# A change to a kernel

A Trainium2 kernel in raw Bass. Each change is traced through the code before it is run; then its result is given, and at the end why.

## The inputs

From the reference program:

~~~python
D_MODEL = 1024
BATCH = 1
SEQ = 256
DEPTH = 1
MOBA_HEAD_DIM = 64
MOBA_HEADS = (D_MODEL // 2) // MOBA_HEAD_DIM
MOBA_WIDTH = MOBA_HEADS * MOBA_HEAD_DIM
MOBA_BLOCK = 256
MOBA_TOPK = 3
Q_BLOCK = 128
GLA_HEADS = 4
GLA_VAL_DIM = (D_MODEL // 2) // GLA_HEADS
GLA_KEY_DIM = GLA_VAL_DIM // 2
GLA_VWIDTH = GLA_HEADS * GLA_VAL_DIM
GLA_KWIDTH = GLA_HEADS * GLA_KEY_DIM
GLA_GATE_RANK = 16
GLA_GATE_TAU = 16.0
GLA_CHUNK = 64
MIX_WIDTH = MOBA_WIDTH + GLA_VWIDTH
IN_COLS = 3 * MOBA_WIDTH + 2 * GLA_KWIDTH + 2 * GLA_VWIDTH + GLA_GATE_RANK
D_FF = 256 * ((8 * D_MODEL // 3 + 255) // 256)
CONV_WIDTH = 3
ROPE_THETA = 10000.0
EPS = 1e-6
MIX_WIDTH_2 = 256
CONV_K = 3
GMLP_GROUPS = 4
GMLP_CHUNK = 128
HEAD_DIM = 64
SB_HEADS = MIX_WIDTH_2 // HEAD_DIM
FOX_HEADS = MIX_WIDTH_2 // HEAD_DIM
N_BRANCH = 4
FFN_HIDDEN = -(-8 * D_MODEL // (3 * 256)) * 256
N_IN = sum(IN_SPLIT_SIZES)
_drawn_inputs = setup_inputs
def setup_inputs(seed=0):
    out = dict(first_inputs(seed))
    for name, value in second_inputs(seed + 1).items():
        if name != "x":
            out[name + "_2"] = value
    return out
def setup_inputs(seed=0):
    import zlib
    import numpy as np
    out = dict(_drawn_inputs(seed))
    spreads = {}
    factors = {'gla_norm_g': 4.744,
     'ffn_norm_g': 3.013,
     'conv_b': 3.082,
     'gmlp_ln_g_2': 5.066,
     'gmlp_ln_b_2': 22.05,
     'fox_q_norm_g_2': 7.994,
     'fox_k_norm_g_2': 8.0,
     'b_spatial_2': 2.783,
     'norm_ffn_g_2': 2.798}
    for name, (base, spread) in spreads.items():
        noise = np.random.default_rng([zlib.crc32(name.encode()), seed]).standard_normal(out[name].shape)
        drawn = base * np.exp(spread * noise) if base else spread * noise
        out[name] = __import__('jax').numpy.asarray(drawn.astype(out[name].dtype))
    for name, factor in factors.items():
        out[name] = (out[name] * factor).astype(out[name].dtype)
    return out
~~~

## The kernel

This version passes the check below. Parts that the changes do not touch are left out, as marked.

~~~python
from contextlib import ExitStack
import numpy as np
import concourse.bass as bass
from concourse import mybir
ALU = mybir.AluOpType
ACT = mybir.ActivationFunctionType
F32 = mybir.dt.float32
F32R = mybir.dt.float32r
AX_X = mybir.AxisListType.X
P = 128
T = 256
TT = T // P
D = 1024
KT = D // P
EPS = 1e-6
NEG = -1e30
HD = 64
SCALE = HD ** -0.5
MOBA_W = 512
MOBA_H = MOBA_W // HD
GLA_H, GLA_K, GLA_V = 4, 64, 128
GLA_KW, GLA_VW, GATE_RANK, GATE_TAU = GLA_H * GLA_K, GLA_H * GLA_V, 16, 16.0
D_FF = 2816
MIX2 = 256
FOX_H = 4
N_BRANCH = 4
SLAB_W = 256
SLAB = KT * SLAB_W
FF = D_FF // SLAB_W
# ... lines 30 to 36 stand in the diff
EARLY = [f"e{n}_{m}" for n in range(2) for m in range(4)]
FFN_ORDER = (["g0", "v0"] + [n for f in range(1, FF - 2) for n in (f"g{f}", f"v{f}", f"d{f - 1}")]
             + [f"{x}{f}" for f in (FF - 2, FF - 1) for x in "gv"] + [f"d{f}" for f in range(FF - 3, FF)])
WARM = 12
TILED = {1: [("ffn1", "g0")], 3: [("ffn2", "g0")]}
FFN_PAIRS = (FF - 3) // 2 - 1
MERGE = [x for m in range(4) for x in ([f"l2_{m}", f"l3_{m}", f"m{m}"] + ([f"o{m - 1}"] if m else []))] + ["o3"]
STREAM = ([("in1", n) for n in IN1] + [("out1", n) for n in OUT1] + [("ffn1", n) for n in FFN_ORDER]
          + [("in2", n) for n in IN2] + [("in2", n) for n in EARLY]
          + [("mix2", n) for n in MERGE] + [("ffn2", n) for n in FFN_ORDER])
NS = len(STREAM)
AT = {key: i for i, key in enumerate(STREAM)}
GLA_LEVELS = [0, 128, 64, 32, 16, 8, 4, 2, 1]
LEVEL_SLAB = {n: max(2, i + 1) for i, n in enumerate(GLA_LEVELS)}
MASKED_LEVELS = [n for n in GLA_LEVELS if n != 128]
LATER_ALONE = 8
C_ID, C_EPS, C_MHALF = 0, 128, 129
C_FIRST = 132
C_NEG, C_ROT, C_COS, C_SIN = (C_FIRST + n for n in (0, 128, 256, 512))
C_LEV = C_FIRST + 768
# ... lines 57 to 63 left out
V_LAY = {}
# ... lines 65 to 74 left out
def build(nc, x_in, slabs_in, vec_in, cst_in, out):
    with ExitStack() as ctx:
# ... lines 77 to 80 left out
        raw = sb("raw", [P, RAW, SLAB])
        hiw = sb("hiw", [P, SPLIT, SLAB], F32R)
        low = sb("low", [P, SPLIT, SLAB], F32R)
        xx = sb("xx", [P, KT, 2, T], F32R)
        xhi, xlo = xx[:, :, 0, :], xx[:, :, 1, :]
        yhi = sb("yhi", [P, KT, T], F32R)
        ylo = sb("ylo", [P, KT, T], F32R)
        h = sb("h", [P, TT, D])
# ... lines 89 to 128 left out
        def s(name):
            if name not in S:
                S[name] = sem(name)
            return S[name]
        raw_full = [sem(f"raw_full{i}") for i in range(RAW)]
        hi_made = sem("hi_made")
        lo_made = sem("lo_made")
# ... lines 136 to 158 left out
        def tenant(name, bank, gives_back=1):
# ... lines 160 to 162 left out
        def bank(name):
            return ps[:, lease[name][0], :]
        def full(name):
            return bank_full[lease[name][0]], lease[name][1]
        def fills(name):
            return bank_full[lease[name][0]], 1
        def frees(name):
            return bank_free[lease[name][0]], 1
        def given_back(name):
            b, _, before, gives_back = lease[name]
            return bank_free[b], before + gives_back
# ... lines 174 to 176 left out
        def take_bank(pe, name):
            b, _, n, _ = lease[name]
            if n:
                pe.wait_ge(bank_free[b], n)
# ... lines 181 to 184 left out
        for i, n in enumerate(IN1):
# ... lines 186 to 202 left out
        for tt in range(TT):
# ... lines 204 to 232 left out
        for i, n in enumerate(EARLY):
# ... lines 234 to 246 left out
        for tt in range(TT):
# ... lines 248 to 255 left out
        def hidden_full(k, f, j, i=None):
            b, use, per_pair = hidden_at(k, f, j)
            n = ffn_lease[k][b][0] + use + 1
            return bank_full[4 + b], n if i is None else n + i * per_pair
        def hidden_free(k, f, j, i=None, done=True):
            b, use, per_pair = hidden_at(k, f, j)
            n = ffn_lease[k][b][1] + (use + done) * FREE[k]
            return bank_free[4 + b], n if i is None else n + i * per_pair * FREE[k]
        def ffn_splits(k, f):
            b = AT[(k, "g0")]
            if f == 0:
                return [b + 3], [], [b + 4], []
            if f == FF - 1:
                return [], [], [b + 3 * FF - 1], [b + 3 * FF] if b + 3 * FF < NS else []
            n = b + 5 + 3 * (f - 1)
            return [n], [n + 1], [n + 2], []
        down_used = {"ffn1": sem("down_used1"), "ffn2": sem("down_used2")}
        proj_used = {"out1": sem("proj_used1"), "mix2": sem("proj_used2")}
        def consumed(n, i=None):
            stage, name = STREAM[n]
# ... lines 276 to 281 stand in the diff
                    return down_used[stage], f + 1 if i is None else f + 1 + 2 * i
                return hidden_full(stage, f, "gv".index(name[0]), i)
            if stage == "out1":
                return proj_used[stage], OUT1.index(name) + 1
            if stage == "mix2" and name[0] == "o":
                return proj_used[stage], int(name[1:]) + 1
            if stage == "mix2" and name[0] == "m":
                return full(f"br{name[1:]}_3")
            if name in EARLY or stage == "mix2":
                return full(f"{name}_1")
            return full(name)
        def piece(at, *shape):
            n = int(np.prod(shape))
            assert at + n <= arena_w, (at, shape)
            v = arena[:, at:at + n]
            if len(shape) == 1:
                return v
            names = "abcd"[:len(shape)]
            return v.rearrange(f"p ({' '.join(names)}) -> p {' '.join(names)}", **dict(zip(names, shape)))
        fg2, junk_two = piece(10240, D), piece(11264, D // 2)
        squared = piece(2048, TT, 2, D // 2)
        junk_whole = piece(2560, D)
        gains, gain = piece(12288, KT, P), st[:, 0:KT]
        hn = [piece(at, TT, D) for at in (12288, 0, 12288, 12288)]
        rows_of = {1: [piece(7680, TT, 256)], 3: [piece(7680, TT, 256)]}
# ... lines 307 to 311 left out
        gv = piece(6912, TT, 2, 256)
        grT = piece(7936, GLA_H, T)
        Adiag = piece(8960, 2, 4, P)
        Aoff = piece(9984, 2, 2, P)
        qpre, mrot = [piece(10496, 2, T), piece(14592, 2, T)], piece(11008, 2, T)
# ... lines 317 to 319 left out
        mv = piece(13568, TT, 2, 256)
# ... lines 321 to 336 left out
        sv = piece(8192, TT, 256)
        fqp, fkp = piece(5632, FOX_H, T), piece(9216, FOX_H, T)
        fv = piece(10240, TT, 256)
        fz = piece(10752, T)
        uT, vt = piece(11264, 2, T), piece(11776, TT, 256)
        vn = piece(12288, TT, 256)
# ... lines 343 to 360 left out
            return full(f"mo{hh // 2}" if hh < 8 else f"fo{(hh - 8) // 2}")
        def column_half(t, c):
            return t.rearrange("p (k c) -> p k c", k=KT)[:, :, c * P:(c + 1) * P]
        def level_halves(t, i):
            L = GLA_LEVELS[1 + i]
            v = t.rearrange("p a b -> p (a b)").rearrange("p (n l) -> p n l", n=2 * T // (2 * L))
            return v[:, :, 0:L], v[:, :, L:2 * L]
        def halves(ap):
            return ap.rearrange("p (a b) -> p a b", b=128)[:, 0:3:2, :]
        block = ctx.enter_context(nc.Block())
        @block.sync
        def _(sp):
            for tt in range(TT):
                sp.dma_start(h[:, tt, :], x_in[tt * P:(tt + 1) * P, :]).then_inc(s(f"x{tt}_in"), 16)
            sp.dma_start(cst[:, 0:C_FIRST], cst_in[:, 0:C_FIRST]).then_inc(s("cst_first_in"), 16)
            sp.dma_start(vec[:, 0:V_FIRST], vec_in[:, 0:V_FIRST]).then_inc(s("vec_first_in"), 16)
            sp.dma_start(raw[:, 0, :], slabs_in[0]).then_inc(raw_full[0], 16)
            for j in range(1, RAW):
                sp.dma_start(raw[:, j, :], slabs_in[j]).then_inc(raw_full[j], 16)
# ... lines 380 to 386 stand in the diff
                    rope_i = ROPED.index(IN1[n - 5])
                    sp.wait_ge(*given_back(IN1[n - 5]))
                    if rope_i >= 2:
                        sp.wait_ge(s("roped"), rope_i - 1)
                    for b in range(4):
                        sp.dma_start(qswap[rope_i % 2][32 * (b ^ 1):32 * (b ^ 1) + 32], qpre[rope_i % 2][32 * b:32 * b + 32])\
                          .then_inc(s(f"swapped{rope_i}"), 16)
            with sp.Fori(4, NS // RAW) as i:
                for j in range(RAW):
                    sp.wait_ge(lo_made, i * RAW + (j + 1 - RAW))
                    sp.dma_start(raw[:, j, :], slabs_in[i * RAW + j]).then_inc(raw_full[j], 16)
            for n in range(NS // RAW * RAW, NS):
                sp.wait_ge(lo_made, n - RAW + 1)
                sp.dma_start(raw[:, n % RAW, :], slabs_in[n]).then_inc(raw_full[n % RAW], 16)
            sp.wait_ge(s("h_made"), 14)
            sp.dma_start(out[0:P, :], h[:, 0, :]).then_inc(s("out_sent"), 16)
            sp.wait_ge(s("h_made"), 15)
            sp.dma_start(out[P:T, 0:D // 2], h[:, 1, 0:D // 2]).then_inc(s("out_sent"), 16)
            sp.wait_ge(s("h_made"), 16)
            sp.dma_start(out[P:T, D // 2:], h[:, 1, D // 2:]).then_inc(s("out_sent"), 16)
            sp.wait_ge(s("out_sent"), 16 * (TT + 1))
        @block.gpsimd
        def _(pool):
# ... lines 410 to 417 left out
            def residual_roots():
                for tt in range(TT):
# ... lines 420 to 434 left out
            pool.wait_ge(*given_back("gk"))
            pool.wait_ge(s("gates_summed"), 1)
            for i, L in enumerate(GLA_LEVELS[1:]):
# ... lines 438 to 447 left out
            for tt in range(TT):
# ... lines 449 to 456 left out
            for tt in range(TT):
# ... lines 458 to 460 left out
            for j, dst in enumerate((fqp, fkp)):
# ... lines 462 to 466 left out
            for tt in range(TT):
                inverse_roots(3, tt)
        @block.scalar
        def _(act):
            me = Chain("act_step")
            def rnd(n, i=None):
                act.wait_ge(raw_full[n % RAW], 16 * (n // RAW + 1) if i is None else 16 * (n // RAW + 1) + i * 32)
                if n >= SPLIT:
                    act.wait_ge(*consumed(n - SPLIT, i))
                act.activation(hiw[:, n % SPLIT, :], raw[:, n % RAW, :], ACT.Copy).then_inc(hi_made, 1)
# ... lines 477 to 493 left out
            def first_turned():
                for kt in range(KT):
                    act.wait_ge(*full(f"n0_{kt // 2}"))
                    act.activation(xhi[:, kt, :], bank(f"n0_{kt // 2}")[:, kt % 2 * T:(kt % 2 + 1) * T], ACT.Copy,
# ... lines 498 to 506 left out
            def tile_turned(n, tt):
                for kt in range(KT):
# ... lines 509 to 511 left out
                    act.activation(xhi[:, kt, tt * P:(tt + 1) * P], bank(name)[:, k * P:(k + 1) * P], ACT.Copy,
# ... lines 513 to 517 left out
            def evacuate(name, dst, func=ACT.Copy, scale=1.0):
                act.wait_ge(*full(name))
                src = bank(name)
                if len(dst.shape) == 3:
                    src = src.rearrange("p (a b) -> p a b", a=dst.shape[1])
                return act.activation(dst, src, func, scale=scale).then_inc(*frees(name))
# ... lines 524 to 531 left out
            act.wait_ge(raw_full[0], 16)
            for c in range(2):
                act.activation(column_half(hiw[:, 0, :], c), column_half(raw[:, 0, :], c), ACT.Copy)\
# ... lines 535 to 539 left out
            evacuate("gq", gqT, scale=SCALE)
# ... lines 541 to 549 left out
            evacuate("gk", gkT)
# ... lines 551 to 566 left out
                act.activation(pex[hh % 2][:, 128:384], bank(f"{pre}{hh % 8}")[:, 128:384], ACT.Exp, scale=SCALE,
                               bias=st[:, c + 1:c + 2], accum_out=st[:, c + 3:c + 4])\
                   .then_inc(*frees(f"{pre}{hh % 8}"))
            def turned_name(hh):
                return f"mt{hh}" if hh < 8 else f"ft{hh - 8}"
            def turned_probs(hh, pt):
                name = turned_name(hh)
                act.wait_ge(*full(name))
                if hh % 8 >= 2:
                    act.wait_ge(*pv_done(hh - 2))
                act.activation(pt[hh % 2], bank(name)[:, 0:384], ACT.Copy).then_inc(*frees(name))
            def head_out(name, chunk):
                act.wait_ge(*full(name))
                act.activation(yhi[:, chunk, :], bank(name)[:, 0:T], ACT.Copy).then_inc(s("head_hi"), 1)
            def gla_norm(j):
                act.wait_ge(*full(f"gs{j}"))
                act.activation(orr[j], bank(f"gs{j}").rearrange("p (a b) -> p a b", a=2), ACT.Ln,
                               scale=1.0 / GLA_V, bias=eps).then_inc(*frees(f"gs{j}"))
                act.wait_ge(*given_back(f"gs{j}"))
                act.activation(orr[j], orr[j], ACT.Exp, scale=-0.5).then_inc(s("o_rstd"), 1)
# ... lines 587 to 594 stand in the diff
            decay(1)
            for k in range(2, 12):
                name = IN1[k]
                if name in ROPED:
# ... lines 599 to 605 stand in the diff
                        act.activation(osq[j], bank(f"go{j}").rearrange("p (a b) -> p a b", a=2),
                                       ACT.Square).then_inc(s("o_sq"), 1)
                        evacuate(f"go{j}", og[j])
                if k < 11:
                    rnd(k + 3)
                if k == 2:
                    diag01()
                if 2 <= k <= 7:
                    decay(k)
                if k == 11:
                    for j in range(2):
                        gla_norm(j)
                if k >= 6:
                    turned_probs(k - 6, pt1)
                if k >= 5:
                    softmax_head(k - 5, "ms", pex1)
                if k in (8, 10):
                    head_out(f"mo{(k - 8) // 2}", (k - 8) // 2)
            act.wait_ge(*given_back("gr1"))
            tables("silu_and_others")
            act.activation(grT, grT, ACT.Silu).then_inc(s("silu_gates"), 1)
# ... lines 627 to 636 left out
            first_ffn = AT[("ffn1", "g0")]
# ... lines 638 to 640 left out
            for tt in range(TT):
# ... lines 642 to 732 left out
            b2 = AT[("in2", IN2[0])]
# ... lines 734 to 762 left out
            def fox_norms():
                for j, n in enumerate(("fqs", "fks")):
# ... lines 765 to 775 left out
            for k in range(19):
                if k < 11 and IN2[k] in ("sq", "sk", "sv", "fv", "cc", "u", "v"):
                    evacuate(IN2[k], {"sq": sqT, "sk": skT, "sv": sv, "fv": fv, "cc": cc, "u": uT, "v": vt}[IN2[k]])
# ... lines 779 to 807 left out
                if k == 15:
# ... lines 809 to 811 left out
                    for tt in range(TT):
# ... lines 813 to 815 left out
            base = AT[("mix2", "l2_0")]
# ... lines 817 to 823 left out
            for m in range(4):
# ... lines 825 to 828 left out
                for j in range(2):
                    rnd_to(AT[("mix2", f"l{2 + j}_{m}")] + 3)
# ... lines 831 to 833 left out
                rnd_to(AT[("mix2", f"m{m}")] + 3)
# ... lines 835 to 838 left out
                if m:
                    rnd_to(AT[("mix2", f"o{m - 1}")] + 3)
            rnd_to(AT[("ffn2", "g0")] + 1)
            square(3, 0, 0)
            for tt in range(TT):
# ... lines 844 to 846 left out
            rnd_to(AT[("ffn2", "g0")] + 2)
# ... lines 848 to 850 left out
        def _(dve):
            me = Chain("dve_step")
            def res(n, i=None):
                dve.wait_ge(hi_made, n + 1 if i is None else n + 1 + 6 * i)
                dve.tensor_tensor(low[:, n % SPLIT, :], raw[:, n % RAW, :], hiw[:, n % SPLIT, :].bitcast(F32),
                                  ALU.subtract).then_inc(lo_made, 1)
            def first_rows():
                dve.wait_ge(s("x1_in"), 16)
                half = h[:, 1, D // 2:]
                dve.tensor_tensor_reduce(junk_dve, half, half, 1.0 / D, EPS, ALU.mult, ALU.add,
                                         stat(0, 2)).then_inc(s("ssq1_made"), 1)
                for tt in range(TT):
                    dve.wait_ge(s("rstd_made"), tt + 1)
                    for nh in range(2):
                        cols = slice(nh * 512, (nh + 1) * 512)
                        dve.tensor_scalar(hn[0][:, tt, cols], h[:, tt, cols], norm_scale(0, tt), None, ALU.mult)\
                           .then_inc(s("rows_scaled"), 1)
            def first_turned():
                for kt in range(KT):
                    dve.wait_ge(s("xhi_made"), (kt | 1) + 1)
                    dve.scalar_tensor_tensor(
                        out=xlo[:, kt, :], in0=bank(f"n0_{kt // 2}")[:, kt % 2 * T:(kt % 2 + 1) * T],
                        scalar=V("ng0")[:, kt:kt + 1], in1=xhi[:, kt, :].bitcast(F32), op0=ALU.mult,
# ... lines 874 to 879 left out
            def half_sum(n):
                dve.wait_ge(s("h_made"), 4 * (n - 1) + 2)
                dve.wait_ge(s("eps_added"), 1 if n == 1 else 2)
                half = h[:, 0, D // 2:]
                dve.tensor_tensor_reduce(junk_dve, half, half, 1.0 / D, stat(n, 2), ALU.mult, ALU.add,
# ... lines 885 to 906 left out
            def tile_turned(n, tt, kts):
                for kt in kts:
# ... lines 909 to 911 left out
                    t_ = slice(tt * P, (tt + 1) * P)
                    dve.scalar_tensor_tensor(
                        out=xlo[:, kt, t_], in0=bank(name)[:, k * P:(k + 1) * P],
                        scalar=V(f"ng{n}")[:, kt:kt + 1], in1=xhi[:, kt, t_].bitcast(F32), op0=ALU.mult,
# ... lines 916 to 948 left out
            for (dst, src), (hi, _) in zip(small_parts(sml), small_parts(smh)):
                dve.tensor_tensor(dst, src, hi.bitcast(F32), ALU.subtract).then_inc(s("small_lo"), 1)
            first_turned()
            dve.wait_ge(s("half_hi"), 1)
            dve.tensor_tensor(column_half(low[:, 0, :], 0), column_half(raw[:, 0, :], 0),
                              column_half(hiw[:, 0, :], 0).bitcast(F32), ALU.subtract).then_inc(s("half_lo"), 1)
            dve.wait_ge(hi_made, 1)
            dve.tensor_tensor(column_half(low[:, 0, :], 1), column_half(raw[:, 0, :], 1),
                              column_half(hiw[:, 0, :], 1).bitcast(F32), ALU.subtract).then_inc(lo_made, 1)
# ... lines 958 to 970 left out
            def level_scores(L):
                n = MASKED_LEVELS.index(L)
# ... lines 973 to 990 left out
            def rope(i, name, dst):
                dve.wait_ge(*given_back(name))
                me.step(dve, dve.tensor_tensor(dst, qpre[i % 2], C(C_COS, T).unsqueeze(1).broadcast_to([P, 2, T]), ALU.mult))
# ... lines 994 to 1024 left out
            def gla_gated(j):
                dve.wait_ge(s("silu_gates"), 1)
                for c in range(2):
                    hh = 2 * j + c
                    ins = dve.scalar_tensor_tensor(out=orr[j][:, c, :], in0=orr[j][:, c, :],
                                                   scalar=V("glag")[:, hh:hh + 1], in1=grT[:, hh, :], op0=ALU.mult,
# ... lines 1031 to 1036 left out
            for k in range(1, 12):
# ... lines 1038 to 1046 left out
                for i, n in enumerate(ROPED):
                    if IN1.index(n) + 1 == k:
# ... lines 1049 to 1072 left out
            first_ffn = AT[("ffn1", "g0")]
# ... lines 1074 to 1190 left out
            b2 = AT[("in2", IN2[0])]
            weighted_norm((down_used["ffn1"], FF), b2 + 1)
            res(b2 + 2)
            for tt in range(TT):
# ... lines 1195 to 1219 left out
            def fox_normed(j):
# ... lines 1221 to 1223 left out
                for par in range(2):
                    r = slice(64 * par, 64 * par + 64)
# ... lines 1226 to 1248 left out
            def layer_norm_sums():
                dve.wait_ge(s("v_gelu"), 2)
                me.step(dve, dve.tensor_scalar(st[:, 28:30], st[:, 42:44], -1.0 / MIX2, None, ALU.mult))
                for tt in range(TT):
                    ins = dve.tensor_scalar(vn[:, tt, :], vt[:, tt, :], st[:, 28 + tt:29 + tt], None, ALU.add)
                me.step(dve, ins)
                for tt in range(TT):
# ... lines 1256 to 1258 left out
            def layer_norm():
                dve.wait_ge(s("v_rstd"), 1)
                for tt in range(TT):
# ... lines 1262 to 1329 left out
            for m in range(4):
                for j in range(2):
                    for c in range(2):
                        gate_sum(f"l{2 + j}_{m}", c, sgl[m % 2][:, j, c * T:(c + 1) * T])
                    res_to(AT[("mix2", f"l{2 + j}_{m}")] + 3)
                for n in range(N_BRANCH):
                    if n == N_BRANCH - 1:
                        res_to(AT[("mix2", f"m{m}")] + 2)
# ... lines 1338 to 1358 left out
                res_to(AT[("mix2", f"m{m}")] + 3)
                if m:
                    res_to(AT[("mix2", f"o{m - 1}")] + (3 if m < 3 else 2))
            norm(3, (proj_used["mix2"], 4))
            res_to(AT[("ffn2", "g0")] + 2)
# ... lines 1364 to 1367 left out
        def _(pe):
# ... lines 1369 to 1371 left out
            def first_turn():
                for q in range(4):
                    take_bank(pe, f"n0_{q}")
                keep_clock("n0_3", WARM)
                pe.wait_ge(s("cst_first_in"), 16)
                for tt in range(TT):
                    for kt in range(KT):
# ... lines 1379 to 1382 left out
                        if tt == TT - 1 and kt % 2:
                            mm.then_inc(*fills(f"n0_{kt // 2}"))
            def turn_tile(n, tt):
                for kt in range(KT):
                    name, k = turned_at(n, tt, kt)
                    if k == 0:
                        take_bank(pe, name)
# ... lines 1390 to 1392 left out
                    if kt == KT - 1 or turned_at(n, tt, kt + 1)[1] == 0:
                        mm.then_inc(*fills(name))
            def tile_slab(norm, i, tt, middle=None):
                name, n = f"rows{norm}_{i}_{tt}", AT[TILED[norm][i]]
                hi, lo = slab_views(n, KT)
                t_ = slice(tt * P, (tt + 1) * P)
                take_bank(pe, name)
                o = bank(name)[:, 0:256]
                pe.wait_ge(lo_made, n + 1)
                for kt in range(KT):
                    if kt % 2 == 0:
                        pe.wait_ge(s("xhi_made"), KT + 16 * (norm - 1) + 8 * tt + kt + 2)
                    pe.matmul(o, xhi[:, kt, t_], hi[:, kt, :], start=kt == 0, stop=False)
                    pe.matmul(o, xhi[:, kt, t_], lo[:, kt, :], start=False, stop=False)
                if middle is not None:
                    middle()
                for kt in range(KT):
# ... lines 1410 to 1412 left out
                    mm = pe.matmul(o, xlo[:, kt, t_], hi[:, kt, :], start=False, stop=kt == KT - 1)
                mm.then_inc(*fills(name))
            def turn_back(norm, i, o):
                for tt in range(TT):
                    pe.wait_ge(*given_back(f"rows{norm}_{i}_{tt}"))
                for tt in range(TT):
# ... lines 1419 to 1425 left out
            def three(o, whi, wlo, mhi, mlo, start, stop):
                pe.matmul(o, whi, mhi, start=start, stop=False)
                pe.matmul(o, whi, mlo, start=False, stop=False)
                return pe.matmul(o, wlo, mhi, start=False, stop=stop)
            def slab_views(n, rows):
                return [t[:, n % SPLIT, :].rearrange("p (k c) -> p k c", k=rows) for t in (hiw, low)]
            def feature_major(o, n, norm=None):
                hi, lo = slab_views(n, KT)
                for c in range(2):
                    for kt in range(KT):
                        turned(norm if c == 0 else None, kt)
                        cc_ = slice(c * P, (c + 1) * P)
                        mm = three(o[:, c * T:(c + 1) * T], hi[:, kt, cc_], lo[:, kt, cc_], xhi[:, kt, :],
                                   xlo[:, kt, :], kt == 0, kt == KT - 1)
                return mm
            def feature_major_wide(banks, n, low_made, middle=None):
                hi, lo = slab_views(n, KT)
                for c in range(2):
                    cc_ = slice(c * P, (c + 1) * P)
                    for kt in range(KT):
                        pe.matmul(banks[:, c, :], hi[:, kt, cc_], xx[:, kt].rearrange("p a b -> p (a b)"),
# ... lines 1447 to 1450 left out
                for c in range(2):
                    cc_ = slice(c * P, (c + 1) * P)
                    for kt in range(KT):
                        mm = pe.matmul(banks[:, c, 0:T], lo[:, kt, cc_], xhi[:, kt, :], start=False, stop=kt == KT - 1)
                return mm
            def gate_slab(stage, name):
                n = AT[(stage, name)]
                hi, lo = slab_views(n, KT)
                pe.wait_ge(lo_made, n + 1)
                for c in range(2):
                    take_bank(pe, f"{name}_{c}")
                    o, cc_ = bank(f"{name}_{c}"), slice(c * P, (c + 1) * P)
                    for kt in range(KT):
                        pe.matmul(o, hi[:, kt, cc_], xx[:, kt].rearrange("p a b -> p (a b)"), start=kt == 0, stop=False)
                    for kt in range(KT):
                        mm = pe.matmul(o[:, 0:T], lo[:, kt, cc_], xhi[:, kt, :], start=False, stop=kt == KT - 1)
                    mm.then_inc(*fills(f"{name}_{c}"))
            def value_tile(name, tt, parts, last=True):
                n = AT[("in2", name)]
                hi, lo = slab_views(n, KT)
                t_ = slice(tt * P, (tt + 1) * P)
                o = bank(name)[:, tt * 256:(tt + 1) * 256]
                mm = None
                for part in parts:
                    if part == "high":
                        pe.wait_ge(hi_made, n + 1)
                    elif part in ("both", "low"):
                        pe.wait_ge(lo_made, n + 1)
                    for kt in range(KT):
                        stop = last and part == parts[-1] and kt == KT - 1
                        if part in ("high", "both"):
                            if kt % 2 == 0:
                                pe.wait_ge(s("xhi_made"), KT + 16 + 8 * tt + kt + 2)
                            mm = pe.matmul(o, xhi[:, kt, t_], hi[:, kt, :], start=kt == 0, stop=False)
                        if part in ("low", "both"):
                            mm = pe.matmul(o, xhi[:, kt, t_], lo[:, kt, :], start=False, stop=stop)
                        if part == "second":
# ... lines 1488 to 1490 left out
                            mm = pe.matmul(o, xlo[:, kt, t_], hi[:, kt, :], start=False, stop=stop)
                return mm
            def feature_major_late(o, n):
                hi, lo = slab_views(n, KT)
                for c in range(2):
                    for kt in range(KT):
                        for m in (xhi, xlo):
                            pe.matmul(o[:, c * T:(c + 1) * T], hi[:, kt, c * P:(c + 1) * P], m[:, kt, :],
                                      start=c == 0 and kt == 0 and m is xhi, stop=False)
                pe.wait_ge(lo_made, n + 1)
                for c in range(2):
                    for kt in range(KT):
                        mm = pe.matmul(o[:, c * T:(c + 1) * T], lo[:, kt, c * P:(c + 1) * P], xhi[:, kt, :], start=False,
                                       stop=c == 1 and kt == KT - 1)
                return mm
            def feature_half(o, n, c):
                hi, lo = slab_views(n, KT)
                cc_ = slice(c * P, (c + 1) * P)
                for kt in range(KT):
                    mm = three(o[:, c * T:(c + 1) * T], hi[:, kt, cc_], lo[:, kt, cc_], xhi[:, kt, :], xlo[:, kt, :],
                               kt == 0, kt == KT - 1)
                return mm
            def token_major(o, n, middle=None):
                hi, lo = slab_views(n, KT)
                for tt in range(TT):
                    if tt and middle is not None:
                        middle()
                    for kt in range(KT):
                        t_ = slice(tt * P, (tt + 1) * P)
# ... lines 1520 to 1525 stand in the diff
                pe.wait_ge(lo_made, n + 1)
                ins = how(bank(name), n) if norm is None else how(bank(name), n, norm)
                ins.then_inc(*fills(name))
            def small_product(name, cols, norm=None):
                take_bank(pe, name)
                pe.wait_ge(s("small_lo"), 2)
                for kt in range(KT):
                    turned(norm, kt)
                    mm = three(bank(name)[:, 0:T], smh[:, kt, cols], sml[:, kt, cols], xhi[:, kt, :], xlo[:, kt, :],
                               kt == 0, kt == KT - 1)
                mm.then_inc(*fills(name))
            def out_quarter(n, q, chunks, yh, yl, acc, first, last):
                hi, lo = slab_views(n, 2)
                tt, nh = q // 2, q % 2
                for j in range(2):
                    mm = three(acc, yh[:, chunks[j], tt * P:(tt + 1) * P], yl[:, chunks[j], tt * P:(tt + 1) * P],
                               hi[:, j, nh * 512:(nh + 1) * 512], lo[:, j, nh * 512:(nh + 1) * 512],
                               first and j == 0, last and j == 1)
                if last and q < 3:
                    mm.then_inc(s("quarter_out"), 1)
                return mm
            def out_slab(n, chunks, yh, yl, accs, first, last, middle=None):
                for q in range(4):
                    if q in (1, 2) and middle is not None:
                        middle[q - 1]()
                    mm = out_quarter(n, q, chunks, yh, yl, accs[q], first, last)
# ... lines 1552 to 1554 left out
            small_product("gg", slice(0, 128), 0)
            take_bank(pe, "gq")
            keep_clock("gq", 2)
            pe.wait_ge(s("half_lo"), 1)
            feature_half(bank("gq"), AT[("in1", "gq")], 0)
            pe.wait_ge(lo_made, 1)
            feature_half(bank("gq"), AT[("in1", "gq")], 1).then_inc(*fills("gq"))
            take_bank(pe, "z")
# ... lines 1563 to 1567 left out
            mm.then_inc(*fills("z"))
            project("in1", "gk", feature_major)
            def level(L):
                if L:
                    i = GLA_LEVELS.index(L) - 1
                    pe.wait_ge(s("level_scaled"), i + 1)
                    q_ = k_ = Dl[i % 2]
                else:
                    pe.wait_ge(*given_back("gq"))
                    pe.wait_ge(*given_back("gk"))
                    q_, k_ = gqT, gkT
                for par in range(2):
                    take_bank(pe, f"lev{L}_{par}")
                last = [None, None]
                for c in range(2):
                    for blk in range(1 if L == 128 else 2):
                        for par in range(2):
                            o, r = bank(f"lev{L}_{par}"), slice(64 * par, 64 * par + 64)
                            b = slice(blk * P, (blk + 1) * P)
# ... lines 1587 to 1592 left out
                for par in range(2):
                    last[par].then_inc(*fills(f"lev{L}_{par}"))
            pe.wait_ge(s("cst_rest_in"), 16)
            def softmax_scores(p):
                pair = [(bank(f"ms{i}"), slice(64 * (i % 2), 64 * (i % 2) + 64)) for i in (2 * p, 2 * p + 1)]
                for i in (2 * p, 2 * p + 1):
                    take_bank(pe, f"ms{i}")
                pe.wait_ge(s("roped"), 2 if p < 2 else 4)
                for o, r in pair:
                    pe.matmul(o[:, 0:P], qT[r, p, 0:P], kT[r, p, 0:P], start=True, stop=True)
                for i, (o, r) in enumerate(pair):
                    pe.matmul(o[:, P:3 * P], qT[r, p, P:T], kT[r, p, :], start=True, stop=True)\
                      .then_inc(*fills(f"ms{2 * p + i}"))
            def turn_probs(hh, name, pex):
                take_bank(pe, name)
# ... lines 1608 to 1610 left out
                mm.then_inc(*fills(name))
            def values(name, heads):
                take_bank(pe, name)
                for par, (pt, v0, v1) in enumerate(heads):
                    pe.matmul(bank(name)[64 * par:64 * par + 64, 0:T], v0, pt[:, 0:T], start=True, stop=False)
                for par, (pt, v0, v1) in enumerate(heads):
                    mm = pe.matmul(bank(name)[64 * par:64 * par + 64, P:T], v1, pt[:, T:T + P], start=False, stop=True)
                mm.then_inc(*fills(name))
            def moba_values(p):
                for i in (2 * p, 2 * p + 1):
                    pe.wait_ge(*given_back(f"mt{i}"))
                cols = [slice((i % 4) * HD, (i % 4 + 1) * HD) for i in (2 * p, 2 * p + 1)]
                values(f"mo{p}", [(pt1[j], mv[:, 0, p // 2, cols[j]], mv[:, 1, p // 2, cols[j]]) for j in range(2)])
            def gla_values(hh):
                name, o = f"go{hh // 2}", hh % 2 * T
                if hh % 2 == 0:
                    take_bank(pe, name)
                cols = slice((hh % 2) * GLA_V, (hh % 2 + 1) * GLA_V)
                par, c = hh % 2, hh // 2
                pe.matmul(bank(name)[:, o:o + P], gv[:, 0, hh // 2, cols], Adiag[:, par, 2 * c, :], start=True, stop=True)
                pe.matmul(bank(name)[:, o + P:o + T], gv[:, 0, hh // 2, cols], Aoff[:, par, c, :], start=True, stop=False)
                mm = pe.matmul(bank(name)[:, o + P:o + T], gv[:, 1, hh // 2, cols], Adiag[:, par, 2 * c + 1, :],
                               start=False, stop=True)
                if hh % 2:
                    mm.then_inc(*fills(name))
            def gla_sums(j):
                take_bank(pe, f"gs{j}")
                pe.wait_ge(s("o_sq"), j + 1)
                pe.matmul(bank(f"gs{j}"), ones, osq[j].rearrange("p a b -> p (a b)"), start=True, stop=True)\
# ... lines 1640 to 1651 stand in the diff
                    for j in range(2):
                        gla_sums(j)
                if k >= 5 and k % 2:
                    softmax_scores((k - 5) // 2)
                for L in levels_after.get(k, []):
                    level(L)
# ... lines 1658 to 1664 stand in the diff
                k, s_ = int(n[1:]), AT[("out1", n)]
                if c == 0:
                    for q in range(4):
                        take_bank(pe, f"w1_{q}")
                if k < 2:
                    pe.wait_ge(*given_back(f"mo{2 * k + 1}"))
                else:
                    pe.wait_ge(s("gy_lo"), k - 1)
                pe.wait_ge(lo_made, s_ + 1)
                out_slab(s_, (2 * k, 2 * k + 1), yhi, ylo, [bank(f"w1_{q}") for q in range(4)], c == 0,
                         c == len(OUT1) - 1, middle)\
# ... lines 1676 to 1682 stand in the diff
            out_1(3)
            def ffn_up(k, f, i=None, parts=2):
                n = AT[(k, f"g{f}")]
                for j in range(parts):
                    pe.wait_ge(*hidden_free(k, f, j, i, done=False))
                    halves_made = n + j + 1 if i is None else n + j + 1 + 6 * i
                    pe.wait_ge(hi_made, halves_made)
                    up_made = feature_major_wide(wide_hidden(j), n + j, (lo_made, halves_made))
                    up_made.then_inc(hidden_full(k, f, j)[0], 1)
            def last_up():
                n = AT[("ffn1", f"v{FF - 1}")]
                pe.wait_ge(*hidden_free("ffn1", FF - 1, 1, done=False))
                pe.wait_ge(lo_made, n + 1)
                hi, lo = slab_views(n, KT)
                for c in range(2):
                    cc_ = slice(c * P, (c + 1) * P)
                    for kt in range(KT):
                        mm = three(last_hidden(c), hi[:, kt, cc_], lo[:, kt, cc_], xhi[:, kt, :], xlo[:, kt, :], kt == 0,
                                   kt == KT - 1)
                mm.then_inc(hidden_full("ffn1", FF - 1, 1)[0], 1)
            def ffn_up_first(k):
                norm, n = {"ffn1": 1, "ffn2": 3}[k], AT[(k, "v0")]
# ... lines 1705 to 1712 left out
                feature_major_wide(wide_hidden(1), n, (lo_made, n + 1), back).then_inc(hidden_full(k, 0, 1)[0], 1)
            def ffn_down(k, f, i=None):
                n = AT[(k, f"d{f}")]
                if f == 0:
                    for q in range(4):
                        take_bank(pe, f"{k}_acc{q}")
                pe.wait_ge(s(f"g_lo_{k}"), f + 1 if i is None else f + 1 + 2 * i)
                pe.wait_ge(lo_made, n + 1 if i is None else n + 1 + 6 * i)
# ... lines 1721 to 1746 left out
            def ffn_down_last_two(k):
                for tt in range(TT):
                    for f in (FF - 2, FF - 1):
                        n, par = AT[(k, f"d{f}")], f % 2
                        pe.wait_ge(s(f"g_lo_{k}"), f + 1)
                        pe.wait_ge(lo_made, n + 1)
# ... lines 1753 to 1760 left out
            def stick_scores(p):
                pair = [(bank(f"ss{i}"), slice(64 * (i % 2), 64 * (i % 2) + 64)) for i in (2 * p, 2 * p + 1)]
                for i in (2 * p, 2 * p + 1):
                    take_bank(pe, f"ss{i}")
                pe.wait_ge(*given_back("sk"))
                for o, r in pair:
                    pe.matmul(o[:, 0:T], skT[r, p, 0:P], sqT[r, p, :], start=True, stop=True)
                for i, (o, r) in enumerate(pair):
                    pe.matmul(o[:, T:T + P], skT[r, p, P:T], sqT[r, p, P:T], start=True, stop=True)\
                      .then_inc(*fills(f"ss{2 * p + i}"))
            def stick_sums(i):
                name = f"sr{i}"
                take_bank(pe, name)
                pe.wait_ge(s("stick_soft"), i + 1)
                pe.matmul(bank(name)[:, 0:3 * P], C(C_SUF), Lt[i % 2], start=True, stop=False)
                pe.matmul(bank(name)[:, P:2 * P], ones, Lt[i % 2][:, 2 * P:3 * P], start=False, stop=True)\
                  .then_inc(*fills(name))
            def stick_values(p):
                pe.wait_ge(s("stick_w"), 2 * p + 2)
                cols = [slice(i * HD, (i + 1) * HD) for i in (2 * p, 2 * p + 1)]
                values(f"so{p}", [(wt[j], sv[:, 0, cols[j]], sv[:, 1, cols[j]]) for j in range(2)])
            def fox_scores(i):
                name = f"fs{i}"
                take_bank(pe, name)
# ... lines 1785 to 1789 left out
                mm.then_inc(*fills(name))
            def fox_values(p):
                for i in (2 * p, 2 * p + 1):
                    pe.wait_ge(*given_back(f"ft{i}"))
                cols = [slice(i * HD, (i + 1) * HD) for i in (2 * p, 2 * p + 1)]
                values(f"fo{p}", [(pt2[j], fv[:, 0, cols[j]], fv[:, 1, cols[j]]) for j in range(2)])
            def fox_norm(j):
                name = ("fqs", "fks")[j]
                take_bank(pe, name)
                pe.wait_ge(s("f_sq"), j + 1)
                pe.matmul(bank(name), C(C_HEAD), fsq[j].rearrange("p a b -> p (a b)"), start=True, stop=True)\
                  .then_inc(*fills(name))
            def spatial_gate():
                take_bank(pe, "gm")
                pe.wait_ge(s("v_normed"), 1)
                wsp = V("wsp").rearrange("p (a b) -> p a b", a=4)
                for g in range(4):
                    r = slice(64 * (g % 2), 64 * (g % 2) + 64)
# ... lines 1808 to 1811 left out
                mm.then_inc(*fills("gm"))
            for k, name in enumerate(IN2 + EARLY):
                how = token_major if name == "fv" else feature_major
                if k == 0:
                    take_bank(pe, "v")
                    value_tile("v", 0, ("both", "second"))
                    take_bank(pe, "sv")
# ... lines 1819 to 1821 left out
                    value_tile("sv", 0, ("low",))
                    value_tile("v", 1, ("second",)).then_inc(*fills("v"))
                elif k == 1:
                    value_tile("sv", 1, ("both", "second")).then_inc(*fills("sv"))
                elif name in EARLY:
                    gate_slab("in2", name)
                else:
                    project("in2", name, how)
                if k == 3:
                    small_product("f", slice(16, 144))
# ... lines 1832 to 1850 left out
            def mix_out(m):
                n = AT[("mix2", f"o{m}")]
                if m == 0:
                    for q in range(4):
                        take_bank(pe, f"w2_{q}")
                pe.wait_ge(s("merged_lo"), m + 1)
                pe.wait_ge(lo_made, n + 1)
# ... lines 1858 to 1860 left out
            for m in range(4):
                for j in range(2):
                    gate_slab("mix2", f"l{2 + j}_{m}")
                n_ = AT[("mix2", f"m{m}")]
                pe.wait_ge(lo_made, n_ + 1)
# ... lines 1866 to 1869 left out
                hi, lo = [t[:, n_ % SPLIT, :].rearrange("p (n k c) -> p n k c", n=4, k=2) for t in (hiw, low)]
                for n in range(N_BRANCH):
                    take_bank(pe, f"br{m}_{n}")
                    for c in range(2):
                        for k in range(2):
                            c_ = slice(c * P, (c + 1) * P)
                            mm = three(bank(f"br{m}_{n}")[:, c * T:(c + 1) * T], hi[:, n, k, c_], lo[:, n, k, c_],
                                       yhi[:, 2 * n + k, :], ylo[:, 2 * n + k, :], k == 0, k == 1)
                    mm.then_inc(*fills(f"br{m}_{n}"))
# ... lines 1879 to 1883 left out
def constants():
# ... lines 1885 to 1888 left out
    half = HD // 2
    for k in range(P):
        if k % HD < half:
            c[k + half, C_ROT + k] = -1
        else:
            c[k - half, C_ROT + k] = 1
    freq = (1.0 / (np.float32(10000.0) ** (np.arange(0, HD, 2, dtype=np.float32) / np.float32(HD)))).astype(np.float32)
    ang = (np.arange(T, dtype=np.float32)[None, :] * freq[np.arange(P) % half][:, None]).astype(np.float32)
    c[:, C_COS:C_COS + T] = np.cos(ang)
    c[:, C_SIN:C_SIN + T] = np.sin(ang)
    for n, L in enumerate(MASKED_LEVELS):
# ... lines 1900 to 1917 left out
IN1_AT = {"mq0": 0, "mq1": 256, "mk0": 512, "mk1": 768, "mv0": 1024, "mv1": 1280, "gq": 1536, "gk": 1792, "gv0": 2048,
          "gv1": 2304, "gr0": 2560, "gr1": 2816}
# ... lines 1920 to 1922 left out
def slab(stage, name, w):
    k = int(name[1:]) if name[1:].isdigit() else 0
    if stage == "in1":
        return columns(w["w_in"], IN1_AT[name])
    if stage == "in2":
# ... lines 1928 to 1930 left out
    if stage == "out1":
        return rows(w["w_out"], k)
    if stage == "mix2":
# ... lines 1934 to 1938 left out
    up, down = ("w_ffn_up", "w_ffn_down") if stage == "ffn1" else ("w_ffn_in_2", "w_ffn_out_2")
# ... lines 1940 to 1944 left out
def small_inputs(w):
    v = np.zeros((P, V_W), np.float32)
    def put(name, a):
        lo, hi = V_LAY[name]
        v[0:a.shape[0], lo:hi] = a
    for n, name in enumerate(("attn_norm_g", "ffn_norm_g", "norm_mix_g_2", "norm_ffn_g_2")):
# ... lines 1951 to 1972 left out
def kernel(**inputs):
# ... lines 1974 to 1979 left out
    arrays = {
        "in_x": np.ascontiguousarray(w["x"][0]),
        "in_slabs": np.stack([slab(stage, name, w).reshape(P, SLAB) for stage, name in STREAM]),
# ... lines 1983 to 1991 left out
~~~

## The check

Each version is built for the chip and then run in the instruction-level simulator with its race detector on. The run must end, and the outputs must be finite and agree with the reference within bounds. A version can fail by a data race, a semaphore race, a deadlock, NaN or inf, wrong values, a read of memory that it has not written, or a refusal by the build. The simulator fills memory that was never written with NaN and refuses most reads of bytes that still belong to an earlier tile.

## Change 1, to the kernel above

~~~diff
--- before.py
+++ after.py
@@ -30,7 +30,8 @@
 RAW = 3
 OUT1_BANKS = (0, 1, 3, 4)
 SPLIT = 3
-IN1 = ["gq", "gk", "mq0", "mk0", "mv0", "mq1", "mk1", "mv1", "gv0", "gv1", "gr0", "gr1"]
+IN1 = ["gq", "gk", "mq0", "mk0", "mq1", "mk1", "mv0", "mv1", "gv0", "gv1", "gr0", "gr1"]
+VALUE_PAIRS = [("mv0", "mv1"), ("gv0", "gv1")]
 ROPED = ["mq0", "mk0", "mq1", "mk1"]
 IN2 = ["v", "sv", "sq", "sk", "fq", "fk", "fv", "cc", "cx", "cb", "u"]
 OUT1 = ["o0", "o2", "o3", "o1"]
@@ -276,6 +277,9 @@
             for norm, slabs in TILED.items():
                 if (stage, name) in slabs:
                     return full(f"rows{norm}_{slabs.index((stage, name))}_1")
+            for started, (first, _) in enumerate(VALUE_PAIRS):
+                if (stage, name) == ("in1", first):
+                    return s("pair_started"), started + 1
             if stage in FREE:
                 f = int(name[1:])
                 if name[0] == "d":
@@ -380,7 +384,15 @@
             sp.dma_start(cst[:, C_FIRST:], cst_in[:, C_FIRST:]).then_inc(s("cst_rest_in"), 16)
             for n in range(RAW, 4 * RAW):
                 sp.wait_ge(lo_made, n - RAW + 1)
-                sp.dma_start(raw[:, n % RAW, :], slabs_in[n]).then_inc(raw_full[n % RAW], 16)
+                pairs = [p for p in VALUE_PAIRS if IN1[n] in p]
+                if pairs:
+                    first = AT[("in1", pairs[0][0])]
+                    half = slice((n - first) * SLAB // 2, (n - first + 1) * SLAB // 2)
+                    sp.dma_start(raw[:, n % RAW, :].rearrange("p (s c) -> p s c", s=2),
+                                 slabs_in[first:first + 2, :, half].rearrange("s p c -> p s c"))\
+                      .then_inc(raw_full[n % RAW], 16)
+                else:
+                    sp.dma_start(raw[:, n % RAW, :], slabs_in[n]).then_inc(raw_full[n % RAW], 16)
                 if n == 2 * RAW - 1:
                     sp.dma_start(vec[:, V_FIRST:], vec_in[:, V_FIRST:]).then_inc(s("vec_rest_in"), 16)
                 if IN1[n - 5] in ROPED:
@@ -587,8 +599,8 @@
             def gla_hi(j):
                 act.wait_ge(s("gy_made"), j + 1)
                 act.activation(yhi[:, 4 + 2 * j:6 + 2 * j, :], orr[j], ACT.Copy).then_inc(s("gy_hi"), 1)
-            DST = {"mq0": qpre[0], "mk0": qpre[1], "mq1": qpre[0], "mk1": qpre[1], "mv0": mv[:, :, 0, :],
-                   "mv1": mv[:, :, 1, :], "gv0": gv[:, :, 0, :], "gv1": gv[:, :, 1, :], "gr0": grT[:, 0:2, :],
+            DST = {"mq0": qpre[0], "mk0": qpre[1], "mq1": qpre[0], "mk1": qpre[1], "mv0": mv[:, 0],
+                   "mv1": mv[:, 1], "gv0": gv[:, 0], "gv1": gv[:, 1], "gr0": grT[:, 0:2, :],
                    "gr1": grT[:, 2:4, :]}
             ropes = 0
             decay(0)
@@ -599,7 +611,11 @@
                     if ropes >= 2:
                         act.wait_ge(s("roped"), ropes - 1)
                     ropes += 1
-                evacuate(name, DST[name])
+                pairs = [p for p in VALUE_PAIRS if name in p]
+                if pairs and name == pairs[0][1]:
+                    evacuate(pairs[0][0], DST[pairs[0][0]])
+                if not pairs or name == pairs[0][1]:
+                    evacuate(name, DST[name])
                 if k == 10:
                     for j in range(2):
                         act.wait_ge(*full(f"go{j}"))
@@ -1520,6 +1536,22 @@
                         mm = three(o[:, tt * 256:(tt + 1) * 256], xhi[:, kt, t_], xlo[:, kt, t_], hi[:, kt, :],
                                    lo[:, kt, :], kt == 0, kt == KT - 1)
                 return mm
+            def value_pair(pair, part):
+                n = AT[("in1", pair[part])]
+                hi, lo = [t[:, n % SPLIT, :].rearrange("p (s k c) -> p s k c", s=2, k=KT // 2) for t in (hiw, low)]
+                pe.wait_ge(lo_made, n + 1)
+                for tt in range(TT):
+                    if part == 0:
+                        take_bank(pe, pair[tt])
+                    t_ = slice(tt * P, (tt + 1) * P)
+                    for j in range(KT // 2):
+                        kt = part * KT // 2 + j
+                        mm = three(bank(pair[tt]), xhi[:, kt, t_], xlo[:, kt, t_], hi[:, :, j, :], lo[:, :, j, :],
+                                   kt == 0, kt == KT - 1)
+                    if part:
+                        mm.then_inc(*fills(pair[tt]))
+                if part == 0:
+                    mm.then_inc(s("pair_started"), 1)
             def project(stage, name, how, norm=None):
                 n = AT[(stage, name)]
                 take_bank(pe, name)
@@ -1640,12 +1672,16 @@
                   .then_inc(*fills(f"gs{j}"))
             for k in range(2, 12):
                 name = IN1[k]
-                project("in1", name, token_major if name[1] == "v" else feature_major)
+                if name[1] == "v":
+                    value_pair(*next((p, p.index(name)) for p in VALUE_PAIRS if name in p))
+                else:
+                    project("in1", name, feature_major)
                 if k == 10:
                     for par in range(2):
                         pe.wait_ge(*given_back(f"lev{GLA_LEVELS[-1]}_{par}"))
                     pe.wait_ge(*given_back("lev128_1"))
-                    pe.wait_ge(*given_back("gv1"))
+                    for name_ in VALUE_PAIRS[1]:
+                        pe.wait_ge(*given_back(name_))
                     for hh in range(GLA_H):
                         gla_values(hh)
                 if k == 11:
@@ -1658,7 +1694,8 @@
                 if k >= 6:
                     turn_probs(k - 6, f"mt{k - 6}", pex1)
                 if k in (8, 10):
-                    pe.wait_ge(*given_back("mv0"))
+                    for name_ in VALUE_PAIRS[0]:
+                        pe.wait_ge(*given_back(name_))
                     moba_values((k - 8) // 2)
             def out_1(c, middle=None):
                 n = OUT1[c]
@@ -1676,7 +1713,6 @@
                     .then_inc(proj_used["out1"], 1)
             out_1(0)
             turn_probs(6, "mt6", pex1)
-            pe.wait_ge(*given_back("mv1"))
             moba_values(2)
             out_1(1)
             out_1(2, (lambda: turn_probs(7, "mt7", pex1), lambda: moba_values(3)))
~~~

### Trace

1. The hunks in order.
 - `IN1` becomes gq 0, gk 1, mq0 2, mk0 3, mq1 4, mk1 5, mv0 6, mv1 7, gv0 8, gv1 9, gr0 10, gr1 11. `VALUE_PAIRS` is new.
 - `consumed` returns `pair_started` 1 for slab 6 and 2 for slab 8.
 - SP loads slabs 6 to 9 as two half slabs each into `raw` slots 0, 1, 2, 0.
 - `DST` for mv and gv is now indexed by token tile.
 - ACT evacuates both banks of a pair at the second name.
 - `value_pair` is new on PE. It writes two banks over two slabs.
 - The PE loop calls it, and the waits on mv and gv are regrouped.
 - The mv1 wait before `moba_values(2)` goes.

2. DMA contents. For n = 6, first = 6 and `half` = 0:1024. For n = 7 it is 1024:2048. Both sides are [128, 2, 1024]: the destination is `"p (s c) -> p s c"` and the source is `slabs_in[6:8, :, half]` with s and p swapped on the DRAM side. A slab is read as (k c) with k = 8 and c = 256, so half 0 holds kt 0..3 of both slabs and half 1 holds kt 4..7. The partition is dim 0 on the SBUF side. Each load adds 16 to one `raw_full`, so the count `16 * (n // RAW + 1)` is unchanged. Reuse of the slot waits on `lo_made >= n - 2`, as for the other slabs.

3. Matmul operands. The view `"p (s k c)"` with s = 2, k = 4 has size 2048. `hi[:, :, j, :]` is [128, 2, 256], 512 moving columns with a step of 1024 elements between the two runs. The Trainium skill allows 128x512 moving elements and an output of one 2 KiB bank, and `bank(pair[tt])` is exactly 512 fp32. kt = `part * KT // 2 + j` gives 0..3 and then 4..7, so `xhi[:, kt]` matches the half loaded. Is the unflattened moving operand a problem? The element counts agree, and every later dim is an element step along the partition. No printed line refuses it.

4. Accumulation. `start=kt == 0` is true only on the first matmul of part 0, once per bank; part 1 continues with start False. Could something clear the bits between k = 6 and k = 7? The bank stays leased until ACT frees it at k = 7, and other PE work goes to other leased banks. The two names must have different banks, and neither may be shared with work taken between the parts. The bank numbers are in the omitted lines 184 to 202. Stop falls at kt = 7.

5. Fills and ordering. Part 1 increments `fills(mv0)` after tile 0 and `fills(mv1)` after tile 1. ACT at k = 7 waits `full("mv0")` and copies, then `full("mv1")` and copies. `pair_started` rises on the last matmul of part 0, and matmuls complete in program order, so it covers both tiles. Only those two matmuls increment it, and the thresholds 1 and 2 match.

6. Reuse of the split slots. Slab 6 is in slot 0. `rnd(9)` at ACT k = 6 waits `pair_started >= 1`, which is PE k = 6. `rnd(10)` at k = 7 waits `full("mv1")`, the last reader of slab 7. `rnd(11)` at k = 8 waits `pair_started >= 2`; `rnd(12)` at k = 9 waits `full("gv1")`. DVE's `res(9)` waits `hi_made >= 10`, so the overwrite of `low` follows the same release. Could ACT hang at k = 6? It skips the evacuation and waits for PE part 0, which needs `lo_made >= 7`. `rnd(6)` was issued at ACT k = 3, with `consumed(3)` = full of mk0. No cycle.

7. Bank waits in `value_pair`. At k = 6 PE takes the banks of mv0 and mv1 together. If projections alternate over two banks, these are the banks of mq1 and mk1, freed by ACT at k = 4 and k = 5. At k = 8 gv0 and gv1 need mv0 and mv1 freed, which ACT does at the start of its k = 7. If another product of k = 6 held mv1's bank before it in lease order, PE would wait for itself. The lines that decide this are omitted; nothing printed shows such sharing.

8. The earlier ropes. SP swaps now fall at n = 7, 8, 9, 10 and DVE ropes at k = 3, 4, 5, 6.
 - `evacuate("mq1")` at ACT k = 4 waits `roped >= 1`, which is DVE k = 3. That needs swapped0 from SP n = 7, hence `lo_made >= 5`, and `rnd(4)` precedes ACT k = 2.
 - mk1 at ACT k = 5 waits `roped >= 2`: DVE k = 4, SP n = 8, `lo_made >= 6`, with `rnd(5)` at ACT k = 2.
 - Rope 2 at DVE k = 5 needs SP n = 9, `lo_made >= 7` and mq1 freed at ACT k = 4; `rnd(6)` came at k = 3.
 - Rope 3 at DVE k = 6 needs SP n = 10, `lo_made >= 8`, with `rnd(7)` at ACT k = 4.

 The distance from rope index to required slab stays k + 1, as with the old positions. SP's extra wait before slab 10 is for mq1, which needs only slabs up to 6, so loading does not depend on itself. DVE's own `res` calls per k are omitted.

9. Do the earlier ropes overwrite anything live? `qpre[0]` and `qpre[1]` are guarded by `roped` on ACT, and rope runs after the swap DMA. SP waits `roped >= rope_i - 1` before reusing `qswap`. The destinations qT and kT are not printed. `mv` occupies 13568 to 14592 and ends where `qpre[1]` begins. `hn[0]`, 12288 to 14336, overlaps mv, but its rows were turned before the first projection. mv0's region is now written later than before, mv1's at the same k.

10. Values. Bank mv0 now holds tile 0 with both column slabs, and `mv[:, 0]` is [P, 2, 256]; `evacuate` reshapes the bank with a = 2, so s lands on the third index. `moba_values` reads `mv[:, 0, p // 2, cols]`, tile then slab, which agrees. `gla_values` reads `gv[:, 0, hh // 2, cols]`, also in agreement.

11. Waits before reading. At k = 8 PE waits `given_back` of both mv0 and mv1, which ACT delivers at k = 7. ACT reaches it without needing `mo0`: `head_out` of mo0 is at ACT k = 8. The removed mv1 wait is thus covered two trips earlier on the same engine. At k = 10 PE waits both gv names, freed at ACT k = 9. `softmax_scores(2)` at k = 9 still waits `roped >= 4`, now met sooner.

12. Weighing. The riskiest new access is the pair of banks held across two trips, with `hiw` slot 0 rewritten between them. It is closed by `return s("pair_started"), started + 1` and by the `given_back` waits. What remains open is the unseen bank assignment and the unflattened moving operand; neither shows a fault in the printed lines. The forecast is that the version passes.

Verdict before the run: it passes the check (chance of passing: 81 in 100).

### Result

The version passed the check. It also gave the right result on a Trainium2 chip.

## Why change 1 passed

A near version deadlocked:

~~~text
DeadlockException: Deadlock detected!
simulate(): machine quiescent with 13 timeline(s) still parked — deadlock:
  Core 0: DVE waits for ACT, ACT waits for PE, PE waits for DVE.
  The program has branches, so an instruction said to be still to come may never run.
  Core 0: DVE is stuck at I-1587 (TensorTensor, kernel.py:871): hi_made (Sem103) is 20 and must be >= 21. ACT I-518 (Activation, kernel.py:488) would add 1, but ACT is stuck at it; 72 more instructions would add to it.
[cut]
~~~

From that version to this one:

~~~diff
--- before.py
+++ after.py
@@ -278,7 +278,7 @@
                 if (stage, name) in slabs:
                     return full(f"rows{norm}_{slabs.index((stage, name))}_1")
-            for i, (first, _) in enumerate(VALUE_PAIRS):
+            for started, (first, _) in enumerate(VALUE_PAIRS):
                 if (stage, name) == ("in1", first):
-                    return s("pair_started"), i + 1
+                    return s("pair_started"), started + 1
             if stage in FREE:
                 f = int(name[1:])
~~~

The easiest break is the name of a loop variable. `consumed(n, i=None)` passes its parameter on after the new loop: `hidden_full(stage, f, "gv".index(name[0]), i)` and `f + 1 if i is None else f + 1 + 2 * i`. The rule comes from the code, as Python: a for loop rebinds a name of its function, and the loop runs for slabs of every stage, not only for in1.

In the near version `for i, (first, _) in enumerate(VALUE_PAIRS)` left `i` at 1. The passing version's `started` leaves `i` as the caller gave it.

The message fits. `hi_made` is 20, so slabs 0 to 19 are rounded. The next is slab 20 (`d0` of ffn1: g0 is 16, v0 17, g1 18, v1 19). Its `rnd` waits `consumed(n - SPLIT)`, slab 17, `v0`. With `i` equal to 1 the count becomes `n + i * per_pair`, one pair too high. That is likely the wait ACT I-518 is stuck at.

In1 slabs never use the caller's `i`, and `TILED` slabs return before the loop.

The trace in hindsight. The outcome was right, but the line that the near run shows to be decisive was not examined. Step 6 checked only the returned values of the new branch in `consumed`, not what its loop leaves for the ffn stages. Those values, 1 and 2, are right.

Step 11 is false in "covered two trips earlier": after the wait at k = 8 the trips 9, 10 and 11 follow, three of them, before the place of the removed wait. The coverage itself holds.

Step 7 rests on left-out bank lines and a guess that projections alternate over two banks; step 9 rests on left-out lines for the turning of `hn[0]`. The pass settles, for this run, that the bank assignment and the unflattened `hi[:, :, j, :]` operand work.

To carry over. When a loop is added inside a helper with a defaulted parameter such as `i=None`, check that its loop variable does not rebind that parameter, and follow the later returns for stages the new branch was not meant to touch.
